# A change to a kernel

A Trainium2 kernel in Tile. Each change is traced through the code before it is run; then its result is given, and at the end why.

## The inputs

From the reference program:

~~~python
D_MODEL = 1024
BATCH = 1
SEQ = 256
DEPTH = 2
HEAD_DIM = 64
N_HEADS = D_MODEL // HEAD_DIM
N_KV_HEADS = 4
GROUP = N_HEADS // N_KV_HEADS
ROPE_THETA = 10000.0
RMS_EPS = 1e-6
NEG_INF = -1e30
POS_INF = 1e30
IDX_HEADS = 8
IDX_DIM = HEAD_DIM
DSA_TOPK = 256
DSA_Q_BLOCK = 128
CMP_LEN = 32
CMP_STRIDE = 16
CMP_HIDDEN = 256
SLC_LEN = 64
SLC_TOPN = 16
WINDOW = 512
NSA_Q_BLOCK = 64
N_NSA_BRANCH = 3
D_FF = 256 * ((8 * D_MODEL // 3 + 255) // 256)
N_EXPERTS = 8
TOP_K_EXPERTS = 2
D_FF_EXPERT = 7 * D_MODEL // 2
N_A_LAYERS = max(1, DEPTH // 2)
N_B_LAYERS = DEPTH - N_A_LAYERS
N_DENSE_LAYERS = (DEPTH + 1) // 2
N_MOE_LAYERS = DEPTH // 2
A_WIDTHS = (N_HEADS * HEAD_DIM, N_KV_HEADS * HEAD_DIM, N_KV_HEADS * HEAD_DIM, IDX_HEADS * IDX_DIM, IDX_DIM, IDX_HEADS)
A_IN = sum(A_WIDTHS)
B_IN = N_HEADS * HEAD_DIM + N_NSA_BRANCH * N_HEADS
KV_WIDTH = 2 * N_NSA_BRANCH * N_KV_HEADS * HEAD_DIM
kernel_name = 'yoco_dsa_nsa_adaln_moe_trunk'
F32 = jnp.float32
~~~

The reference program's inputs, by name, type and shape:

~~~text
x: float32 [1, 256, 1024]
c: float32 [1, 1024]
positions: int32 [1, 256]
attn_gain: float32 [2, 1024]
ffn_gain: float32 [2, 1024]
w_ada: float32 [2, 1024, 6144]
b_ada: float32 [2, 6144]
a_w_in: float32 [1, 1024, 2120]
a_w_out: float32 [1, 1024, 1024]
b_w_q: float32 [1, 1024, 1072]
b_w_out: float32 [1, 1024, 1024]
kv_gain: float32 [1024]
w_kv_ada: float32 [1024, 2048]
b_kv_ada: float32 [2048]
w_kv: float32 [1024, 1536]
cmp_pe_k: float32 [32, 64]
cmp_w1_k: float32 [2048, 256]
cmp_w2_k: float32 [256, 64]
cmp_pe_v: float32 [32, 64]
cmp_w1_v: float32 [2048, 256]
cmp_w2_v: float32 [256, 64]
ffn_w_gate: float32 [1, 1024, 2816]
ffn_w_up: float32 [1, 1024, 2816]
ffn_w_down: float32 [1, 2816, 1024]
moe_w_router: float32 [1, 1024, 8]
moe_w_gate: float32 [1, 8, 1024, 3584]
moe_w_up: float32 [1, 8, 1024, 3584]
moe_w_down: float32 [1, 8, 3584, 1024]
final_gain: float32 [1024]
~~~

## The kernel

This version passes the check below. Parts that the changes do not touch are left out, as marked.

~~~python
from contextlib import ExitStack
import numpy as np
import concourse.bass as bass
import concourse.tile as tile
from concourse import mybir
from concourse.masks import make_identity
from concourse._compat import with_exitstack
F32 = mybir.dt.float32
F32R = mybir.dt.float32r
BF16 = mybir.dt.bfloat16
I32 = mybir.dt.int32
U32 = mybir.dt.uint32
AF = mybir.ActivationFunctionType
ALU = mybir.AluOpType
AX = mybir.AxisListType
PSUM = bass.MemoryType.PSUM
D = 1024
SEQ = 256
NT = 2
NH = 16
NKV = 4
GRP = 4
HD = 64
IDXH = 8
TOPK = 64
NCMP = 15
DFF = 2816
NE = 8
DFFE = 3584
# ... lines 30 to 36 stand in the diff
    0x3c23d70a, 0x3bf5b9b0, 0x3bb8449c, 0x3b8a2e77, 0x3b4f3e38, 0x3b1b690d, 0x3ae91528, 0x3aaec98e,
    0x3a83126f, 0x3a44948c, 0x3a136a16, 0x39dd1725, 0x39a5cb60, 0x3978a815, 0x393a7753, 0x390bd472],
    dtype=np.uint32).view(np.float32).reshape(1, 32)
@with_exitstack
def trunk(ctx: ExitStack, tc: tile.TileContext, I, out, dbg=None):
    nc = tc.nc
    V, S, G, T = nc.vector, nc.scalar, nc.gpsimd, nc.tensor
    dbg = dbg or {}
    def dump(name, ap):
        if name in dbg:
            nc.sync.dma_start(dbg[name], ap)
    const = ctx.enter_context(tc.tile_pool(name="const", bufs=1))
    small = ctx.enter_context(tc.tile_pool(name="small", bufs=3))
    psum = ctx.enter_context(tc.tile_pool(name="ps", bufs=1, space=PSUM))
    hlp = ctx.enter_context(tc.tile_pool(name="hl", bufs=4))
    rawp = ctx.enter_context(tc.tile_pool(name="raw", bufs=8))
    xrp = ctx.enter_context(tc.tile_pool(name="xr", bufs=1))
    phA = ctx.enter_context(ExitStack())
    vec = phA.enter_context(tc.tile_pool(name="vec", bufs=1))
    up = phA.enter_context(tc.tile_pool(name="up", bufs=1))
    stAda = ExitStack()
    adap = stAda.enter_context(tc.tile_pool(name="ada", bufs=1))
    once, ring = [], [lambda: rawp.tile([128, 2048], F32, name="raw")]
    def raw_tile():
        if once:
            return once.pop(0)()
        ring.append(ring.pop(0))
        return ring[-1]()
    def ps_mm():
        return psum.tile([128, 512], F32, name="mm", bufs=4)
    def ps_tp():
        return psum.tile([128, 512], F32, name="tp", bufs=2)
    def ps_y():
        return psum.tile([128, 512], F32, name="y", bufs=2)
    ccol = const.tile([128, 8], F32, name="ccol")
    nc.sync.dma_start(ccol, I["c"].rearrange("o (p j) -> (o p) j", j=8))
    cact = const.tile([128, 8], F32, name="cact")
    S.activation(cact, ccol, AF.Silu)
    identF = const.tile([128, 128], F32, name="identF")
    make_identity(nc, identF)
    identB = const.tile([128, 128], BF16, name="identB")
    make_identity(nc, identB)
    onesF = const.tile([128, 128], F32, name="onesF")
    G.memset(onesF, 1.0)
# ... lines 81 to 88 left out
    x_src = I["x"].rearrange("o (t p) d -> p (o t) d", p=128)
    vrow = adap.tile([40, 128], F32, name="vrow")
    nc.scalar.dma_start(vrow[0:16], I["attn_gain"].rearrange("l (k p) -> (l k) p", p=128))
    nc.scalar.dma_start(vrow[16:32], I["ffn_gain"].rearrange("l (k p) -> (l k) p", p=128))
    nc.scalar.dma_start(vrow[32:40], I["kv_gain"].rearrange("(k p) -> k p", p=128))
    brow = adap.tile([112, 128], F32, name="brow")
    nc.scalar.dma_start(brow[0:96], I["b_ada"].rearrange("l (k p) -> (l k) p", p=128))
    nc.scalar.dma_start(brow[96:112], I["b_kv_ada"].rearrange("(k p) -> k p", p=128))
    prow = const.tile([2, 128], I32, name="prow")
    nc.scalar.dma_start(prow, I["positions"].rearrange("o (t p) -> (o t) p", p=128))
    invb = const.tile([128, 32], F32, name="invb")
    inv = I["inv_freq"]
    nc.scalar.dma_start(invb, bass.AP(tensor=inv.tensor, offset=inv.offset, ap=[[0, 128], [1, 32]]))
    cb = const.tile([128, 256], F32, name="cb")
    G.memset(cb, 0.0)
    G.affine_select(cb[:, 128:256], cb[:, 128:256], pattern=[[-1, 128]], compare_op=ALU.is_ge, fill=NEG,
                    base=0, channel_multiplier=1)
    cbB = const.tile([128, 256], BF16, name="cbB")
    V.tensor_copy(cbB, cb)
    tp = ps_tp()
    T.transpose(tp[:, 0:40], vrow, identF[:40, :40])
    gcol = const.tile([128, 40], F32, name="gcol")
    V.tensor_copy(gcol, tp[:, 0:40])
    tp = ps_tp()
    T.transpose(tp[:, 0:112], brow, identF[:112, :112])
# ... lines 114 to 116 left out
    def zero_of(dep):
        zero = small.tile([128, 1], F32, name="hold", bufs=6)
        V.tensor_scalar(zero.bitcast(I32), dep.bitcast(I32), 0, None, op0=ALU.bitwise_and)
# ... lines 120 to 122 left out
    def hold_ada(dep):
        act[0] = small.tile([128, 8], F32, name="act", bufs=2)
        V.tensor_scalar(act[0], cact, zero_of(dep), None, op0=ALU.add)
    def ada(pool, w, col):
        acc = pool.tile([128, 1024], F32, name="acc", bufs=2)
        wv = w.rearrange("(p j) n -> p j n", j=8)
        for j0 in range(0, 8, 2):
            r = raw_tile().rearrange("p (j n) -> p j n", j=2)
            nc.sync.dma_start(r, wv[:, j0:j0 + 2, col:col + 1024])
            for j in range(2):
                cj = act[0][:, j0 + j:j0 + j + 1]
                if j0 + j == 0:
                    V.tensor_scalar(acc, r[:, j], cj, None, op0=ALU.mult)
                else:
                    V.scalar_tensor_tensor(acc, r[:, j], cj, acc, op0=ALU.mult, op1=ALU.add)
            yield acc
    def cols(acc, n):
        p = ps_tp()
        for k in range(n // 128):
            T.matmul(p[:, k:k + 1], acc[:, k * 128:(k + 1) * 128], onesF[:, 0:1], start=True, stop=True)
        return p[:, 0:n // 128]
    def as_shift(dst, p, b0):
        V.tensor_tensor(dst, p, b0, op=ALU.add)
    def as_scale(dst, p, b0, g):
        V.scalar_tensor_tensor(dst, p, 1.0, b0, op0=ALU.add, op1=ALU.add)
        V.tensor_tensor(dst, dst, g, op=ALU.mult)
    def to_cols(dst, b0, gain=None):
        def end(acc):
            p = cols(acc, 1024)
            if gain is None:
                as_shift(dst, p, bcol[:, b0:b0 + 8])
            else:
                as_scale(dst, p, bcol[:, b0:b0 + 8], gcol[:, gain:gain + 8])
        return end
    def bias_rows(name, l, col, pool):
        dst = pool.tile([128, D], F32, name=name)
        b = I["b_ada"]
        nc.sync.dma_start(dst, bass.AP(tensor=b.tensor, offset=b.offset + l * 6 * D + col, ap=[[0, 128], [1, D]]))
        return dst
    def to_rows(dst):
        def end(acc):
            for n in range(2):
                c = slice(n * 512, (n + 1) * 512)
                p = ps_tp()
                T.matmul(p, onesF, acc[:, c], start=True, stop=True)
                V.tensor_tensor(dst[:, c], dst[:, c], p, op=ALU.add)
        return end
    ada_jobs = []
    def ada_job(pool, w, col, end):
        def steps():
# ... lines 173 to 175 left out
        ada_jobs.append(steps())
    def fill(n=1):
        while n > 0 and ada_jobs:
# ... lines 179 to 181 left out
            except StopIteration:
                ada_jobs.pop(0)
    def ada_row(pool, w, col, end, bufs):
        wv = w.rearrange("(p j) n -> p j n", j=8)
        for n in range(2):
            p = ps_y()
            for j0 in (0, 4):
                r = raw_tile().rearrange("p (j n) -> p j n", j=4)
                nc.sync.dma_start(r, wv[:, j0:j0 + 4, col + n * 512:col + (n + 1) * 512])
                for j in range(4):
                    T.matmul(p[32 * j:32 * j + 32, :], cz[:, j0 + j], r[:, j], start=(j0 == 0),
# ... lines 193 to 195 left out
            S.copy(row, p)
            end(row, n)
    def row_to_cols(dst, b0, gain=None):
        def end(row, n):
            ns = slice(n * 4, n * 4 + 4)
            b = bcol[:, b0 + n * 4:b0 + n * 4 + 4]
            p = cols(row, 512)
            if gain is None:
                as_shift(dst[:, ns], p, b)
            else:
                as_scale(dst[:, ns], p, b, gcol[:, gain + n * 4:gain + n * 4 + 4])
        return end
    def row_to_rows(dst):
        def end(row, n):
            p = ps_tp()
            T.matmul(p, onesF, row, start=True, stop=True)
            c = slice(n * 512, (n + 1) * 512)
            V.tensor_tensor(dst[:, c], dst[:, c], p, op=ALU.add)
        return end
    def ada_pe(pool, w, col, end, bufs=2):
        ada_jobs.append(ada_row(pool, w, col, end, bufs))
# ... lines 217 to 222 left out
    def new_stats(after=None):
        zero = small.tile([128, 1], F32, name="zero", bufs=2)
        if after is None:
            G.memset(zero, 0.0)
        else:
            V.tensor_scalar(zero.bitcast(I32), after.bitcast(I32), 0, None, op0=ALU.bitwise_and)
        S.activation(zero, zero, AF.Sqrt)
        stats.append((small.tile([128, NT, 2], F32, name="ss", bufs=2), zero))
    def stat(t, n):
        ss, zero = stats[-1]
        junk = small.tile([128, 512], BF16, name="junk", bufs=1)
        S.activation(junk, h[:, t, n * 512:(n + 1) * 512], AF.Square, bias=zero, accum_out=ss[:, t, n:n + 1])
    def rstd(t, rs):
        ss = stats[-1][0]
        V.tensor_tensor(rs, ss[:, t, 0:1], ss[:, t, 1:2], op=ALU.add)
        V.tensor_scalar(rs, rs, 1.0 / D, EPS, op0=ALU.mult, op1=ALU.add)
        S.activation(rs, rs, AF.Sqrt)
        V.reciprocal(rs, rs)
    def rms(n=0, jobs=False):
        xr = xrp.tile([128, 2048], F32, name="xr").rearrange("p (t d) -> p t d", t=NT)
        res = []
        for t in range(NT):
            rs = small.tile([128, 1], F32, name="rs", bufs=4)
            rstd(t, rs)
            V.tensor_scalar(xr[:, t], h[:, t], rs, None, op0=ALU.mult)
            res.append(xr[:, t])
# ... lines 249 to 253 left out
    def split(hi, lo, src, zero=None, zhi=None):
        if zhi is None:
            S.copy(hi, src)
        else:
            S.activation(hi, src, AF.Identity, bias=zhi)
        if zero is None:
            V.tensor_tensor(lo, src, hi.bitcast(F32), op=ALU.subtract)
        else:
            V.scalar_tensor_tensor(lo, src, zero, hi.bitcast(F32), op0=ALU.add, op1=ALU.subtract)
    def new_u():
        return up.tile([128, 8, SEQ], F32R, name="uh"), up.tile([128, 8, SEQ], F32R, name="ul")
    def mod_T(xn, Ac, Bc, u=None, kks=range(4)):
        uh, ul = u or new_u()
        for kk in kks:
            p = ps_tp()
            for i in range(2):
                k = kk * 2 + i
                for t in range(NT):
                    T.transpose(p[:, i * 256 + t * 128:i * 256 + (t + 1) * 128], xn[t][:, k * 128:(k + 1) * 128], identF)
            for i in range(2):
                k = kk * 2 + i
                pk = p[:, i * 256:(i + 1) * 256]
                u = small.tile([128, SEQ], F32, name="u", bufs=2)
# ... lines 277 to 280 left out
    def stream(src, K, n, fills=0):
        sv = src.rearrange("(k p) n -> p k n", p=128)
        step = min(K, 4 if 256 < n < 512 else 2048 // n)
        for k in range(0, K, step):
            kn = min(step, K - k)
            rv = raw_tile()[:, 0:kn * n].rearrange("p (k n) -> p k n", k=kn)
            nc.sync.dma_start(rv, sv[:, k:k + kn])
            fill(fills)
            yield k, kn, rv
    HLW = 1024
    def split_parts(rv, kk, n):
        step = max(1, HLW // n)
        for k in range(0, kk, step):
            kn = min(step, kk - k)
            wh = hlp.tile([128, HLW], F32R, name="wh")
            wl = hlp.tile([128, HLW], F32R, name="wl")
            whv = wh[:, 0:kn * n].rearrange("p (k n) -> p k n", k=kn)
            wlv = wl[:, 0:kn * n].rearrange("p (k n) -> p k n", k=kn)
            split(whv, wlv, rv[:, k:k + kn], *(wait.pop(0) if wait else ()))
            for i in range(kn):
                yield k + i, whv[:, i], wlv[:, i]
    def parts(src, K, n, fills=0):
        for k0, kk, rv in stream(src, K, n, fills):
            for k, wh, wl in split_parts(rv, kk, n):
                yield k0 + k, wh, wl
    def mm3(dst, xh, xl, wh, wl, start, stop):
        T.matmul(dst, xh, wh, start=start, stop=False)
        T.matmul(dst, xl, wh, start=False, stop=False)
        T.matmul(dst, xh, wl, start=False, stop=stop)
    def proj(uh, ul, src, n, K=8, fills=0, tail=0):
        pt = [ps_mm() for _ in range(NT)]
        held = []
        for k, wh, wl in parts(src, K, n, fills):
# ... lines 314 to 321 left out
    def rope(ps, t, nh, dst, pool, dup=False, w=512):
# ... lines 323 to 339 left out
    def transposes(srcs):
        p = ps_tp()
        for i, s in enumerate(srcs):
            T.transpose(p[:, i * 128:(i + 1) * 128], s, identF)
        return p
# ... lines 345 to 368 left out
    V.tensor_scalar(red, red, MAGIC, None, op0=ALU.add)
    V.tensor_scalar(red, red, MAGIC, None, op0=ALU.subtract)
# ... lines 371 to 388 left out
    for q in range(2):
        p = ps_y()
        for j0 in range(0, 8, 2):
            r = raw_tile().rearrange("p (i j n) -> p i j n", i=2, j=2)
            for i in range(2):
                c0 = 1024 * (1 - i) + q * 512
# ... lines 395 to 417 left out
        for (c0, n), pt in zip(IDXC, pts):
            src = w_in[q * 512:(q + 1) * 512, c0:c0 + n]
            for k, wh, wl in parts(src, 4, n):
                for t in range(NT):
                    s = slice(t * 128, (t + 1) * 128)
                    k8 = q * 4 + k
# ... lines 424 to 427 left out
    ap_ = stA.enter_context(tc.tile_pool(name="attA", bufs=1))
# ... lines 429 to 469 left out
    for t in range(NT):
        rk = ap_.tile([128, 512], F32, name="rq", bufs=3)
# ... lines 472 to 495 left out
    Af1, Bf1 = column("Af1"), column("Bf1")
# ... lines 497 to 500 left out
    for t in range(NT):
        nk = (t + 1) * 128
        ts = slice(t * 128, (t + 1) * 128)
        for gg in range(2):
            po = ps_y()
            for g in (gg * 2, gg * 2 + 1):
# ... lines 507 to 514 left out
                for i in range(2):
                    mx = small.tile([128, 2], F32, name="mx")
# ... lines 517 to 535 left out
            gs = slice(gg * 4, gg * 4 + 4)
# ... lines 537 to 548 left out
    def gated(pool, pg, pu, n, sgb=2):
        sg = pool.tile([128, 512], F32, name="sg", bufs=sgb)
        S.activation(sg[:, 0:n], pg[:, 0:n], AF.Silu)
        V.tensor_tensor(sg[:, 0:n], sg[:, 0:n], pu[:, 0:n], op=ALU.mult)
        return sg
    def hidden_T(th, tl, sg, n):
        p = transposes([sg[:, i * 128:(i + 1) * 128] for i in range(n // 128)])
        pv = p[:, 0:n].rearrange("p (i t) -> p i t", t=128)
        kb = n // 128
        S.copy(th[:, 0:kb], pv)
        V.tensor_tensor(tl[:, 0:kb], pv, th[:, 0:kb].bitcast(F32), op=ALU.subtract)
        return th, tl
    stF = ExitStack()
    fp = stF.enter_context(tc.tile_pool(name="ffn", bufs=1))
# ... lines 563 to 577 left out
    def ffn_down(blocks, ht, last=False):
        c0 = blocks[0][0]
# ... lines 580 to 584 left out
        if not ff:
            ff.append(fp.tile([128, 2048], F32, name="ff").rearrange("p (t d) -> p t d", t=NT))
        for nn in range(2):
            c = slice(nn * 512, (nn + 1) * 512)
            py = [ps_y() for _ in range(NT)]
            held = []
            for k, wh, wl in parts(wd[c0:c0 + kb * 128, nn * 512:(nn + 1) * 512], kb, 512, fills=1):
# ... lines 592 to 594 left out
                for t in range(NT):
                    for k_, wh_, wl_ in held:
                        th, tl = ht[k_ // 4][t]
# ... lines 598 to 607 left out
    pend, ht = [], []
    for c0, n in chunks:
        pg = proj(uh, ul, wg[:, c0:c0 + n], n, fills=1)
        for b in pend[len(ht):]:
            ht.append(ffn_T(b))
        pu = proj(uh, ul, wu[:, c0:c0 + n], n, fills=1)
        cur = (c0, n, [gated(fp, pg[t], pu[t], n, 6) for t in range(NT)])
        if len(pend) == 2:
            ffn_down(pend, ht)
            pend, ht = [], []
# ... lines 618 to 626 left out
    bp = stB.enter_context(tc.tile_pool(name="attB", bufs=1))
    stC = ExitStack()
    cmp_ = stC.enter_context(tc.tile_pool(name="cmpB", bufs=1))
# ... lines 630 to 642 left out
    gf1 = bias_rows("gf1", 1, 5120, const)
# ... lines 644 to 663 left out
    for t in range(NT):
        rk = bp.tile([128, 512], F32, name="rq", bufs=2)
        rope(pt[t][:, 0:256], t, 4, rk, bp, dup=True)
        rv = bp.tile([128, 512], F32, name="rq", bufs=2)
        S.copy(rv.rearrange("p (n u d) -> p n u d", n=4, u=2),
               pt[t][:, 256:512].rearrange("p (n d) -> p n d", d=HD)[:, :, None, :].to_broadcast([128, 4, 2, HD]))
        for kt, src in zip(KT2, (rk, rv)):
# ... lines 671 to 677 left out
    for br in range(2):
        pt = proj(kh, kl, w_kv[:, (br + 1) * 512:(br + 2) * 512], 512, fills=1)
        for t in range(NT):
            rk = bp.tile([128, 512], F32, name="rq", bufs=2)
            rope(pt[t][:, 0:256], t, 4, rk, bp, dup=True)
            S.copy(vB[:, t, br], pt[t][:, 256:512])
            p = transposes([rk[:, i * 128:(i + 1) * 128] for i in range(4)])
            S.copy(kT[:, :, br, t * 128:(t + 1) * 128], p.rearrange("p (i t) -> p i t", i=4))
    Xs = []
    for kt, sfx in zip(KT2, "kv"):
        X = cmp_.tile([128, 16, NKV, NCMP], F32, name="X", bufs=2)
        pe_ = peT[sfx]
        for a in range(2):
            src = kt[:, :, 16 * a:16 * a + 240].rearrange("p g (n b u) -> p b g n u", n=15, b=8)
            for b in range(8):
                V.tensor_scalar(X[:, a * 8 + b], src[:, b, :, :, 0], pe_[:, a * 8 + b:a * 8 + b + 1], None, op0=ALU.add)
        Xs.append(X)
    ph = ps_mm()
    w1s = [stream(I["cmp_w1_" + sfx], 16, 256, fills=1) for sfx in "kv"]
    for pieces in zip(*w1s):
        j0, jn, _ = pieces[0]
        for j in range(j0, j0 + jn):
            for i, (X, (_, _, rv)) in enumerate(zip(Xs, pieces)):
                T.matmul(ph[64 * i:64 * i + 60, 0:256], X[:, j].rearrange("p g n -> p (g n)"), rv[:, j - j0],
# ... lines 702 to 708 left out
    for i, hr in enumerate(hid):
        p = ps_tp()
        ident = identF[64 * i:64 * i + 60, 64 * i:64 * i + 60]
        for cbk in range(2):
            T.transpose(p[:, cbk * 64:cbk * 64 + 60], hr[:, cbk * 128:(cbk + 1) * 128], ident)
# ... lines 714 to 717 left out
        hidT.append(hd)
    p = ps_tp()
    for cbk in range(2):
        T.matmul(p[:, 0:128], w2k[:, cbk].rearrange("p u d -> p (u d)"), hidT[0][:, cbk].rearrange("p g n -> p (g n)"),
# ... lines 722 to 727 left out
    p = ps_tp()
    for g in range(NKV):
        for cbk in range(2):
            hv = cmp_.tile([128, 4, 32], F32, name="hv", bufs=2)
            V.tensor_copy(hv, hidT[1][:, cbk, None, g, :].to_broadcast([128, 4, 32]))
            T.matmul(p[:, g * 64:(g + 1) * 64], hv.rearrange("p i n -> p (i n)"), w2v[:, cbk], start=(cbk == 0),
                     stop=(cbk == 1))
    for hi in range(4):
        rows = slice(hi * 32, hi * 32 + 32)
        V.tensor_copy(VCP[rows, :, hi // 2, (hi % 2) * 64:(hi % 2 + 1) * 64],
                      p[rows, 0:256].rearrange("p (g d) -> p g d", g=4))
    dump("vcp", VCP.rearrange("p g j m -> p (g j) m"))
    stC.close()
    cp = stB.enter_context(tc.tile_pool(name="cp", bufs=1))
    w_q = I["b_w_q"][0]
    sg = bp.tile([128, NT, NH, 3], F32, name="sgate")
# ... lines 744 to 747 left out
    for t in range(NT):
        G.affine_select(cbias[:, t], cbias[:, t], pattern=[[-16, NCMP]], compare_op=ALU.is_ge, fill=NEG,
                        base=t * 128 - 31, channel_multiplier=1)
    G.affine_select(valid[:, 0:1], valid[:, 0:1], pattern=[[0, 1]], compare_op=ALU.is_ge, fill=0.0, base=-31,
                    channel_multiplier=1)
    pcT = cp.tile([128, NKV, SEQ], F32, name="pcT")
    def compressed(gg, t, ps):
        ts = slice(t * 128, (t + 1) * 128)
        rs_ = slice(gg * 4, gg * 4 + 4)
        pp = [ps()[:, 0:60].rearrange("p (r n) -> p r n", r=4) for _ in range(2)]
        for r in range(4):
            pr = gg * 4 + r
            for i in range(2):
                hs = slice(i * 64, (i + 1) * 64)
                T.matmul(pp[i][:, r], qT[hs, pr, ts], kcT[hs, pr // 2], start=True, stop=True)
        s = cp.tile([128, 2, 4, NCMP], F32, name="scmp", bufs=2)
        for i in range(2):
            V.tensor_tensor(s[:, i], pp[i], cbias[:, t, None, :].to_broadcast([128, 4, NCMP]), op=ALU.add)
        sv = s.rearrange("p i r n -> p (i r) n")
        mx = small.tile([128, 8], F32, name="mx16", bufs=2)
        V.tensor_reduce(mx, sv, axis=AX.X, op=ALU.max)
        V.tensor_tensor(sv, sv, mx[:, :, None].to_broadcast([128, 8, NCMP]), op=ALU.subtract)
        S.activation(sv, sv, AF.Exp)
        sm = small.tile([128, 8], F32, name="sm16", bufs=2)
        V.tensor_reduce(sm, sv, axis=AX.X, op=ALU.add)
        rs = small.tile([128, 8], F32, name="rs16", bufs=2)
        V.reciprocal(rs, sm)
        rsv = rs.rearrange("p (i r) -> p i r", i=2)
        V.scalar_tensor_tensor(rsv, rsv, valid[:, t:t + 1],
                               sg[:, t].rearrange("p (r i) b -> p i r b", i=2)[:, :, rs_, 0], op0=ALU.mult, op1=ALU.mult)
        pc = cp.tile([128, 8, 32], F32, name="pc", bufs=2)
        G.memset(pc, 0.0)
        V.tensor_tensor(pc.rearrange("p (r i) n -> p i r n", i=2)[:, :, :, 0:15], s,
                        rsv[:, :, :, None].to_broadcast([128, 2, 4, NCMP]), op=ALU.mult)
        yield
        p = transposes([pc[:, g * 4:(g + 1) * 4].rearrange("p i n -> p (i n)") for g in range(2)])
        S.copy(pcT[:, gg * 2:gg * 2 + 2, ts], p[:, 0:256].rearrange("p (g q) -> p g q", g=2))
    for c0, n, nh in ((768, 304, 4), (0, 512, 8), (512, 256, 4)):
        pt = proj(uh, ul, w_q[:, c0:c0 + n], n, fills=1)
        for t in range(NT):
            if n == 304:
                gx = small.tile([128, 48], F32, name="gx")
                S.activation(gx, pt[t][:, 256:304], AF.Exp, scale=-1.0)
                V.tensor_scalar(gx, gx, 1.0, None, op0=ALU.add)
                V.reciprocal(sg[:, t].rearrange("p h b -> p (h b)"), gx)
# ... lines 793 to 795 left out
            S.activation(qT[:, c0 // 128:c0 // 128 + nh // 2, t * 128:(t + 1) * 128],
                         p[:, 0:nh * HD].rearrange("p (i t) -> p i t", t=128), AF.Copy, scale=0.125)
        if c0 == 0:
            first = compressed(0, 0, ps_y)
            next(first)
    next(first, None)
    ada_pe(bp, w_ada[1], 5120, row_to_rows(gf1), 1)
    drain()
    oh, ol = new_o(up)
    for gg in range(2):
        for t in range(NT):
            nk = (t + 1) * 128
            kbs = t + 1
            ts = slice(t * 128, (t + 1) * 128)
            po = ps_y()
            cnext = iter(()) if gg and t else compressed(gg or t, 1 - t, ps_mm)
            for g in (gg * 2, gg * 2 + 1):
                next(cnext, None)
                for j in range(2):
                    pr = g * 2 + j
                    c = ((g % 2) * 2 + j) * 128
                    pp = [ps_mm()[:, 0:2 * nk].rearrange("p (b k) -> p b k", b=2) for _ in range(2)]
                    for i in range(2):
                        hs = slice(i * 64, (i + 1) * 64)
                        T.matmul(pp[i], qT[hs, pr, ts], kT[hs, g, :, 0:nk], start=True, stop=False)
                    for i in range(2):
                        T.matmul(pp[i][:, :, nk - 128:nk], identB, cbB[:, None, 128:256].to_broadcast([128, 2, 128]),
                                 start=False, stop=True)
                    T.matmul(po[:, c:c + 128], VCP[:, g, j], pcT[:, g, ts], start=True, stop=False)
                    for i in range(2):
                        hd = pr * 2 + i
                        mx = small.tile([128, 2], F32, name="mx")
                        V.tensor_reduce(mx, pp[i], axis=AX.X, op=ALU.max, negate=True)
                        pe = cp.tile([128, 2, SEQ], F32, name="pe", bufs=3)
                        sm = small.tile([128, 2], F32, name="sm")
                        for b in range(2):
                            S.activation(pe[:, b, 0:nk], pp[i][:, b], AF.Exp, bias=mx[:, b:b + 1], accum_out=sm[:, b:b + 1])
                        rs = small.tile([128, 2], F32, name="rs2")
                        V.reciprocal(rs, sm)
                        V.tensor_tensor(rs, rs, sg[:, t, hd, 1:3], op=ALU.mult)
                        for b in range(2):
                            V.tensor_scalar(pe[:, b, 0:nk], pe[:, b, 0:nk], rs[:, b:b + 1], None, op0=ALU.mult)
                        p = transposes([pe[:, b, kb * 128:(kb + 1) * 128] for b in range(2) for kb in range(kbs)])
                        pT = cp.tile([128, 512], F32, name="pT", bufs=3)
                        S.copy(pT[:, 0:2 * nk], p[:, 0:2 * nk])
                        for b in range(2):
                            for kb in range(kbs):
                                o = (b * kbs + kb) * 128
                                T.matmul(po[i * 64:(i + 1) * 64, c:c + 128], vB[:, kb, b, g * 64:(g + 1) * 64],
                                         pT[:, o:o + 128], start=False, stop=(b == 1 and kb == t))
            pov = po.rearrange("p (i q) -> p i q", i=4)
            gs = slice(gg * 4, gg * 4 + 4)
            S.copy(oh[:, gs, ts], pov)
            V.tensor_tensor(ol[:, gs, ts], pov, oh[:, gs, ts].bitcast(F32), op=ALU.subtract)
    stB.close()
    raw2 = ctx.enter_context(tc.tile_pool(name="raw2", bufs=2, side="right"))
    mq = ctx.enter_context(tc.tile_pool(name="moeq", bufs=1, side="right"))
# ... lines 853 to 855 left out
    stP = ExitStack()
    pre = stP.enter_context(tc.tile_pool(name="pre", bufs=1, side="right"))
    xh = mq.tile([128, NT, D], F32R, name="xh")
    xl = mq.tile([128, NT, D], F32R, name="xl")
    io = mq.tile([128, 256], F32, name="iota")
    G.iota(io, pattern=[[1, 256]], base=1, channel_multiplier=0, allow_small_or_imprecise_dtypes=True)
    tri = mq.tile([128, 128], F32, name="tri")
    G.memset(tri, 1.0)
    G.affine_select(tri, tri, pattern=[[1, 128]], compare_op=ALU.is_ge, fill=0.0, base=0, channel_multiplier=-1)
    hT = pre.tile([128, 8, SEQ], F32, name="hT")
    rs = mq.tile([128, NT], F32, name="rsr")
    sel = mq.tile([128, NT, NE], F32, name="sel")
    gate = mq.tile([128, NT, NE], F32, name="egate")
    rk = mq.tile([128, NT, NE], F32, name="rk")
    lgp = [ps_y() for _ in range(NT)]
    pick2 = []
    def router(n):
        for t in range(NT):
            for k in range(n * 4, n * 4 + 4):
                T.matmul(lgp[t][:, 0:NE], hT[:, k, t * 128:(t + 1) * 128], wr[:, k], start=(k == 0), stop=(k == 7))
    def turned(t, n):
        ts = slice(t * 128, (t + 1) * 128)
        p = transposes([h[:, t, (n * 4 + i) * 128:(n * 4 + i + 1) * 128] for i in range(4)])
        (V.tensor_copy if t else S.copy)(hT[:, n * 4:n * 4 + 4, ts], p.rearrange("p (i q) -> p i q", i=4))
    def choose(t):
        lg = mq.tile([128, NE], F32, name="lg", bufs=2)
        V.scalar_tensor_tensor(lg, lgp[t][:, 0:NE], rs[:, t:t + 1], wrb, op0=ALU.mult, op1=ALU.add)
        if "lg" in dbg:
            nc.sync.dma_start(dbg["lg"][:, t], lg)
        m8 = small.tile([128, 8], F32, name="m8")
        V.max(m8, lg)
        ix = small.tile([128, 8], U32, name="ix")
        V.max_index(ix, m8, lg)
        ixf = small.tile([128, 2], F32, name="ixf")
        V.tensor_scalar(ixf, ix[:, 0:2], 1.0, None, op0=ALU.add)
        m0 = small.tile([128, NE], F32, name="m0")
        m1_ = small.tile([128, NE], F32, name="m1")
        V.tensor_scalar(m0, io[:, 0:NE], ixf[:, 0:1], None, op0=ALU.is_equal)
        V.tensor_scalar(m1_, io[:, 0:NE], ixf[:, 1:2], None, op0=ALU.is_equal)
        V.tensor_tensor(sel[:, t], m0, m1_, op=ALU.add)
        pick2.append((m8, m0, m1_))
        p = ps_tp()
        T.matmul(p[:, 0:NE], tri, sel[:, t], start=True, stop=(t == 0))
        if t == 1:
            T.matmul(p[:, 0:NE], onesF, sel[:, 0], start=False, stop=True)
        V.tensor_tensor(rk[:, t], p[:, 0:NE], sel[:, t], op=ALU.mult)
    new_stats(sm[:, 0:1])
    for n in range(2):
        pt = proj(oh, ol, I["b_w_out"][0][:, n * 512:(n + 1) * 512], 512, tail=4 * n)
        for t in range(NT):
            residual(pt[t], ga1, t, n)
            turned(t, n)
            if n == 1:
                rstd(t, rs[:, t:t + 1])
                S.activation(xh[:, t], h[:, t], AF.Copy, scale=rs[:, t:t + 1])
        router(n)
    first = zero_of(rs[:, 1:2])
    for t in range(NT):
        choose(t)
    def low():
        for t in range(NT):
            r = rs[:, t:t + 1]
            if t == 1:
                r = mq.tile([128, 1], F32, name="rs2")
                V.tensor_scalar(r, rs[:, t:t + 1], zero_of(rk[:, 1, 0:1]), None, op0=ALU.add)
            V.scalar_tensor_tensor(xl[:, t], h[:, t], r, xh[:, t].bitcast(F32), op0=ALU.mult, op1=ALU.subtract)
# ... lines 922 to 933 stand in the diff
            w = small.tile([128, 4], F32, name="w4")
            V.scalar_tensor_tensor(w[:, 0:1], m8[:, 1:2], zero, m8[:, 0:1], op0=ALU.add, op1=ALU.subtract)
            S.activation(w[:, 1:2], w[:, 0:1], AF.Exp)
            V.tensor_scalar(w[:, 0:1], w[:, 1:2], 1.0, None, op0=ALU.add)
            V.reciprocal(w[:, 2:3], w[:, 0:1])
# ... lines 939 to 970 stand in the diff
            for i in range(2):
                k = kk * 2 + i
# ... lines 973 to 1015 stand in the diff
    def late_room():
# ... lines 1017 to 1088 stand in the diff
        rstd(t, rs[:, t:t + 1])
    fgb = wide()[:, 0:1024]
# ... lines 1091 to 1098 stand in the diff
    o_dst = out.rearrange("o (t p) d -> p (o t) d", p=128)
    for n in range(2):
        c = slice(n * 512, (n + 1) * 512)
        for t in range(NT):
            V.scalar_tensor_tensor(h[:, t, c], h[:, t, c], rs[:, t:t + 1], fgb[:, c], op0=ALU.mult, op1=ALU.mult)
            nc.sync.dma_start(o_dst[:, t, c], h[:, t, c])
_INS = ['x', 'c', 'positions', 'attn_gain', 'ffn_gain', 'w_ada', 'b_ada', 'a_w_in', 'a_w_out', 'b_w_q', 'b_w_out',
        'kv_gain', 'w_kv_ada', 'b_kv_ada', 'w_kv', 'cmp_pe_k', 'cmp_w1_k', 'cmp_w2_k', 'cmp_pe_v', 'cmp_w1_v',
        'cmp_w2_v', 'ffn_w_gate', 'ffn_w_up', 'ffn_w_down', 'moe_w_router', 'moe_w_gate', 'moe_w_up', 'moe_w_down',
        'final_gain']
def kernel(**inputs):
    import concourse.bacc as bacc
    from concourse.bass_utils import run_bass_kernel_spmd
    nc = bacc.Bacc("TRN2", target_bir_lowering=False, num_devices=1)
    arrays, aps = {}, {}
    for name in _INS + ["inv_freq"]:
        a = INV_FREQ if name == "inv_freq" else np.ascontiguousarray(inputs[name])
        arrays["in_" + name] = a
        aps[name] = nc.dram_tensor("in_" + name, a.shape, mybir.dt.from_np(a.dtype), kind="ExternalInput").ap()
    out = nc.dram_tensor("out_0", (1, SEQ, D), F32, kind="ExternalOutput").ap()
    with tile.TileContext(nc) as tc:
        trunk(tc, aps, out)
    r = run_bass_kernel_spmd(nc, [arrays], core_ids=[0])
    return r.results[0]["out_0"]
~~~

## The check

Each version is built for the chip and then run in the instruction-level simulator with its race detector on. The run must end, and the outputs must be finite and agree with the reference within bounds. A version can fail by a data race, a semaphore race, a deadlock, NaN or inf, wrong values, a read of memory that it has not written, or a refusal by the build. The simulator fills memory that was never written with NaN and refuses most reads of bytes that still belong to an earlier tile. Tile gives a tile its slot at its first write; tiles of one tag take their slots in the order in which the code first writes them, while other ready work may be reordered; a deadlock over slots is found when the kernel is built. The race detector takes semaphore waits and drains, with what follows from them, as order. Queue order serves between TensorE's matmuls and transposes, except in the row-tile case below; on another engine it does not order a compute instruction's write after an earlier compute instruction's read, whatever the distance. It also counts as data races, when nothing orders them, two engines on one PSUM bank and 32-partition quadrant, reads included; two matmuls from different row tiles of one tiling mode into one bank and quadrant; and two Pool instructions in which different Q7 cores both read or both write the same 16 partitions, the cores being counted from each operand's start partition. A wait on an engine's compute instruction covers its earlier compute instructions. Most reads of SBUF or PSUM bytes last written under another tensor's name are refused, padding included.

## Change 1, to the kernel above

~~~diff
--- before.py
+++ after.py
@@ -30,7 +30,6 @@
 EPS = 1e-6
 NEG = -1e30
 SENT = -3e38
-CAP = 128
 INV_FREQ = np.array([
     0x3f800000, 0x3f3ff911, 0x3f0ff59a, 0x3ed7e89b, 0x3ea1e89b, 0x3e72d423, 0x3e361887, 0x3e088d77,
     0x3dcccccd, 0x3d99940d, 0x3d6655c2, 0x3d2cba15, 0x3d0186e3, 0x3cc2434f, 0x3c91ad39, 0x3c5a7bf2,
@@ -922,12 +921,12 @@
         hold((first, None), *[(zero_of(xl[:, 1, 0:1]), first)] * 3)
     dump("h2", h)
     phA.close()
+    stP.close()
     mp = ctx.enter_context(tc.tile_pool(name="moe", bufs=1))
     main, wide = ring[0], lambda: raw2.tile([128, 2048], F32, name="raw")
     once[:] = [main] * 2 + [lambda: raw3.tile([128, 2048], F32, name="raw")] + [main] * 6 + [wide] * 2 \
         + [lambda: xrp.tile([128, 2048], F32, name="xr"), lambda: latep.tile([128, 2048], F32, name="late")]
     ring[:] = [main] * 8 + [wide] * 2
-    stP.close()
     def gates(dep):
         zero = zero_of(dep)
         for t, (m8, m0, m1_) in enumerate(pick2):
@@ -939,32 +938,89 @@
             V.tensor_tensor(w[:, 3:4], w[:, 1:2], w[:, 2:3], op=ALU.mult)
             V.tensor_scalar(m0, m0, w[:, 2:3], None, op0=ALU.mult)
             V.scalar_tensor_tensor(gate[:, t], m1_, w[:, 3:4], m0, op0=ALU.mult, op1=ALU.add)
+    SLOTS = [128] * 4 + [64] * 4
+    ORDER = [0, 4, 1, 5, 2, 6, 3, 7]
+    rkS = mq.tile([128, NT, NE], F32, name="rkS")
+    gateS = mq.tile([128, NT, NE], F32, name="gateS")
+    place, over = {0: 0}, []
+    def rank():
+        p = ps_tp()
+        for t in range(NT):
+            T.matmul(p[:, 0:NE], onesF, sel[:, t], start=(t == 0), stop=(t == 1))
+        cnt = mp.tile([128, NE], F32, name="cnt", bufs=1)
+        V.tensor_copy(cnt, p[:, 0:NE])
+        key = mp.tile([128, NE], F32, name="key", bufs=1)
+        V.scalar_tensor_tensor(key, cnt, 8.0, io[:, 0:NE], op0=ALU.mult, op1=ALU.subtract)
+        V.tensor_scalar(key[:, 0:1], key[:, 0:1], 1e5, None, op0=ALU.add)
+        k8 = mp.tile([128, 8], F32, name="k8", bufs=1)
+        V.max(k8, key)
+        ix = mq.tile([128, 8], U32, name="place")
+        V.max_index(ix, k8, key)
+        ixf = mp.tile([128, NE], F32, name="ixp", bufs=1)
+        V.tensor_scalar(ixf, ix, 1.0, None, op0=ALU.add)
+        one = mp.tile([128, NE, NE], F32, name="one", bufs=1)
+        V.tensor_tensor(one, io[:, None, 0:NE].to_broadcast([128, NE, NE]),
+                        ixf[:, :, None].to_broadcast([128, NE, NE]), op=ALU.is_equal)
+        cS = mp.tile([128, NE], F32, name="cS", bufs=1)
+        for dst, src in ((cS, cnt), *[(d[:, t], x[:, t]) for d, x in ((rkS, rk), (gateS, gate)) for t in range(NT)]):
+            w = mp.tile([128, NE, NE], F32, name="byplace", bufs=2)
+            V.tensor_tensor(w, one, src[:, None, :].to_broadcast([128, NE, NE]), op=ALU.mult)
+            V.tensor_reduce(dst, w, axis=AX.X, op=ALU.add)
+        mx = mp.tile([128, 2], F32, name="cmax", bufs=1)
+        V.tensor_reduce(mx, cS.rearrange("p (u r) -> p u r", u=2), axis=AX.X, op=ALU.max)
+        V.tensor_scalar(mx[:, 1:2], mx[:, 1:2], 64.0, mx[:, 0:1], op0=ALU.add, op1=ALU.max)
+        cint = mq.tile([128, 1], I32, name="cint")
+        V.tensor_copy(cint, mx[:, 1:2])
+        over.append(cint)
+        return ix.bitcast(I32)
     def count():
-        p = ps_tp()
-        for t in range(NT):
-            T.matmul(p[:, 0:NE], onesF, sel[:, t], start=(t == 0), stop=(t == 1))
-        cmax = small.tile([128, 1], F32, name="cmax")
-        V.tensor_reduce(cmax, p[:, 0:NE], axis=AX.X, op=ALU.max)
-        cint = small.tile([128, 1], I32, name="cint")
-        V.tensor_copy(cint, cmax)
-        return nc.values_load(cint[0:1, 0:1], min_val=0, max_val=SEQ,
-                              skip_runtime_bounds_check_because="a count of 256 tokens")
-    turn_of = [0]
-    def slot_inputs():
-        i = turn_of[0] % 3
+        return nc.values_load(over[0][0:1, 0:1], min_val=0, max_val=512,
+                              skip_runtime_bounds_check_because="counts of 256 tokens")
+    def expert_of(r, ix):
+        if r not in place:
+            place[r] = nc.values_load(ix[0:1, r:r + 1], engines=(mybir.EngineType.SP,), min_val=0, max_val=NE - 1,
+                                      skip_runtime_bounds_check_because="an index among 8")
+    def weights(w, r):
+        e = place[r]
+        if isinstance(e, int):
+            return I[w][0, e]
+        return I[w][0][bass.ds(e, 1)].rearrange("o k n -> (o k) n")
+    turn_of = [0, 0]
+    def heavy_inputs():
         turn_of[0] += 1
-        e = xrp.tile([128, 2048], F32, name="xr") if i == 2 else mp.tile([128, 2048], F32, name=f"e{i}")
+        e = mp.tile([128, 2048], F32, name=f"e{turn_of[0] % 2}")
         return [e[:, j * 1024:(j + 1) * 1024].bitcast(F32R).rearrange("p (k c) -> p k c", k=8) for j in range(2)]
+    light_room = []
+    def light_part(i):
+        if not light_room:
+            light_room.append(xrp.tile([128, 2048], F32, name="xr"))
+            gfx = light_part(2)
+            V.tensor_copy(gfx[0:64], gf1[0:64, 0:512])
+            V.tensor_copy(gfx[64:128], gf1[64:128, 512:1024])
+        return light_room[0][:, i * 512:(i + 1) * 512]
+    def light_inputs():
+        turn_of[1] += 1
+        return light_part(turn_of[1] % 2).rearrange("p (k c) -> p k c", k=8)
     CHS = [(c, min(1024, DFFE - c)) for c in range(0, DFFE, 1024)]
     hid_pool, late = [], []
-    def pick(pair, base, got):
-        P = mp.tile([128, NT, 2, CAP], F32R, name="P", bufs=2)
-        for i in range(2):
-            for t in range(NT):
-                V.tensor_scalar(P[:, t, i], io[:, base:base + CAP], rk[:, t, pair * 2 + i:pair * 2 + i + 1], None,
+    def pick(heavy, light, ranks, bases, got):
+        P = mp.tile([128, NT, 256], F32R, name="P", bufs=2)
+        for t in range(NT):
+            if heavy is not None:
+                b = bases[heavy]
+                V.tensor_scalar(P[:, t, 0:128], io[:, b:b + 128], ranks[:, t, heavy:heavy + 1], None, op0=ALU.is_equal)
+            if light is not None:
+                b = bases[light]
+                V.tensor_scalar(P[:, t, 128:256].rearrange("p (u c) -> p u c", u=2),
+                                io[:, None, b:b + 64].to_broadcast([128, 2, 64]), ranks[:, t, light:light + 1], None,
                                 op0=ALU.is_equal)
-        ehl = [slot_inputs() for _ in range(2)]
-        got[pair] = P, ehl
+        if heavy is not None:
+            eh, el = heavy_inputs()
+            got[heavy] = P[:, :, 0:128], (eh, el)
+        if light is not None:
+            ex = light_inputs()
+            got[light] = P[:, :, 128:256], ex
+        a, z = 0 if heavy is not None else 128, 128 if light is None else 192
         for kk in range(4):
             yield
             p = ps_tp()
@@ -973,43 +1029,57 @@
                 n = 0
                 for xx in (xh, xl):
                     for t in range(NT):
-                        T.matmul(p[:, i * 256:(i + 1) * 256], xx[:, t, k * 128:(k + 1) * 128],
-                                 P[:, t].rearrange("p i c -> p (i c)"), start=(n == 0), stop=(n == 3))
+                        T.matmul(p[:, i * 256 + a:i * 256 + z], xx[:, t, k * 128:(k + 1) * 128], P[:, t, a:z],
+                                 start=(n == 0), stop=(n == 3))
                         n += 1
-                u = small.tile([128, SEQ], F32, name="u", bufs=2)
-                pk = p[:, i * 256:(i + 1) * 256]
-                a, b = Af1[:, k:k + 1], Bf1[:, k:k + 1]
-                if i == 0:
-                    S.activation(u, pk, AF.Identity, bias=b, scale=a)
-                else:
-                    V.tensor_scalar(u, pk, a, b, op0=ALU.mult, op1=ALU.add)
-                for q in range(2):
-                    qs = slice(q * CAP, (q + 1) * CAP)
-                    split(ehl[q][0][:, k], ehl[q][1][:, k], u[:, qs])
-    def hidden(e, c0, n, eh, el, between):
+            for i in range(2):
+                k = kk * 2 + i
+                c, b = Af1[:, k:k + 1], Bf1[:, k:k + 1]
+                if heavy is not None:
+                    u = small.tile([128, SEQ], F32, name="u", bufs=2)[:, 0:128]
+                    pk = p[:, i * 256:i * 256 + 128]
+                    if i == 0:
+                        S.activation(u, pk, AF.Identity, bias=b, scale=c)
+                    else:
+                        V.tensor_scalar(u, pk, c, b, op0=ALU.mult, op1=ALU.add)
+                    split(eh[:, k], el[:, k], u)
+                if light is not None:
+                    V.tensor_scalar(ex[:, k], p[:, i * 256 + 128:i * 256 + 192], c, b, op0=ALU.mult, op1=ALU.add)
+    def hidden(r, c0, n, x, between):
         pgu = []
         for w in ("moe_w_gate", "moe_w_up"):
-            pz = [ps_mm() for _ in range(n // 512)]
-            for k, wh, wl in parts(I[w][0, e][:, c0:c0 + n], 8, n):
-                for i, p in enumerate(pz):
-                    cs = slice(i * 512, (i + 1) * 512)
-                    mm3(p, eh[:, k], el[:, k], wh[:, cs], wl[:, cs], k == 0, k == 7)
-                if k % 2 and between:
-                    between.pop(0)()
+            src = weights(w, r)[:, c0:c0 + n]
+            if SLOTS[r] == 128:
+                pz = [ps_mm() for _ in range(n // 512)]
+                for k, wh, wl in parts(src, 8, n):
+                    for i, p in enumerate(pz):
+                        cs = slice(i * 512, (i + 1) * 512)
+                        mm3(p, x[0][:, k], x[1][:, k], wh[:, cs], wl[:, cs], k == 0, k == 7)
+                    if k % 2 and between:
+                        between.pop(0)()
+            else:
+                pz = [ps_mm()]
+                for k0, kn, rv in stream(src, 8, n):
+                    for k in range(k0, k0 + kn):
+                        for i in range(2):
+                            T.matmul(pz[0][64 * i:64 * i + 64, 0:n // 2], x[:, k], rv[:, k - k0, i * n // 2:(i + 1) * n // 2],
+                                     start=(k == 0), stop=(k == 7))
+                        if k % 2 and between:
+                            between.pop(0)()
             pgu.append(pz)
         if not hid_pool:
             st3.close()
             hid_pool.append(ctx.enter_context(tc.tile_pool(name="hid", bufs=1, side="right")))
-        return [gated(hid_pool[0], pg, pu, 512) for pg, pu in zip(*pgu)]
-    def slots(e, P):
+        return [gated(hid_pool[0], pg, pu, 512 if SLOTS[r] == 128 else n // 2) for pg, pu in zip(*pgu)]
+    def slots(r, P):
         PT = hid_pool[0].tile([128, NT, 128], F32R, name="PT", bufs=2)
         p = ps_tp()
         for t in range(NT):
-            T.transpose(p[:, t * 128:(t + 1) * 128], P[:, t, e % 2].bitcast(F32), identF)
+            T.transpose(p[:, t * 128:(t + 1) * 128], P[:, t].bitcast(F32), identF)
         S.copy(PT, p[:, 0:256].rearrange("p (t q) -> p t q", t=NT))
         p = ps_tp()
         for t in range(NT):
-            T.matmul(p[:, 0:1], P[:, t, e % 2].bitcast(F32), gate[:, t, e:e + 1], start=(t == 0), stop=(t == 1))
+            T.matmul(p[:, 0:1], P[:, t].bitcast(F32), gateS[:, t, r:r + 1], start=(t == 0), stop=(t == 1))
         gs = small.tile([128, 1], F32, name="gs", bufs=4)
         V.tensor_copy(gs, p[:, 0:1])
         return PT, gs
@@ -1017,72 +1087,97 @@
         if not late:
             late.append(latep.tile([128, 2048], F32, name="late"))
         return late[0]
-    def down(e, c0, n, tt, py):
-        for k, wh, wl in parts(I["moe_w_down"][0, e][c0:c0 + n], n // 128, 1024):
-            th, tl = tt[k // 4]
-            for nn in range(2):
-                cs = slice(nn * 512, (nn + 1) * 512)
-                mm3(py[nn], th[:, k % 4], tl[:, k % 4], wh[:, cs], wl[:, cs], c0 + k == 0, c0 + k * 128 + 128 == DFFE)
-    def back(py, PT, gs, last):
+    def turned_hidden(r, sg, n):
+        if SLOTS[r] == 128:
+            return hidden_T(*[hid_pool[0].tile([128, 4, 128], F32R, name=x, bufs=2) for x in ("th", "tl")], sg, 512)
+        p = transposes([sg[:, i * 128:(i + 1) * 128] for i in range(n // 256)])
+        lh = hid_pool[0].tile([128, 4, 128], F32, name="lh", tag="th", bufs=2)
+        S.copy(lh[:, 0:n // 256], p[:, 0:n // 2].rearrange("p (i t) -> p i t", t=128))
+        return lh
+    def down(r, c0, n, tt, py):
+        src = weights("moe_w_down", r)[c0:c0 + n]
+        if SLOTS[r] == 128:
+            for k, wh, wl in parts(src, n // 128, 1024):
+                th, tl = tt[k // 4]
+                for nn in range(2):
+                    cs = slice(nn * 512, (nn + 1) * 512)
+                    mm3(py[nn], th[:, k % 4], tl[:, k % 4], wh[:, cs], wl[:, cs], c0 + k == 0,
+                        c0 + k * 128 + 128 == DFFE)
+            return
+        for k0, kn, rv in stream(src, n // 128, 1024):
+            for k in range(k0, k0 + kn):
+                i, j = divmod(k, n // 256)
+                for nn in range(2):
+                    T.matmul(py[0][64 * nn:64 * nn + 64], tt[0][:, j, 64 * i:64 * i + 64],
+                             rv[:, k - k0, nn * 512:(nn + 1) * 512], start=(c0 + k == 0), stop=(c0 + k * 128 + 128 == DFFE))
+    def back(r, py, PT, gs, last):
+        light = SLOTS[r] == 64
         for nn in range(2):
             c = slice(nn * 512, (nn + 1) * 512)
-            yh, yl = (late_room()[:, i * 512:(i + 1) * 512].bitcast(F32R) for i in range(2))
-            V.scalar_tensor_tensor(py[nn], py[nn], gs, gf1[:, c], op0=ALU.mult, op1=ALU.mult)
-            split(yh, yl, py[nn])
+            rows = slice(64 * nn, 64 * nn + 64) if light else slice(0, 128)
+            if not (light and nn):
+                yh, yl = (late_room()[:, i * 512:(i + 1) * 512].bitcast(F32R) for i in range(2))
+                V.scalar_tensor_tensor(py[nn], py[nn], gs, light_part(2) if light else gf1[:, c], op0=ALU.mult, op1=ALU.mult)
+                split(yh, yl, py[nn])
             yield
             for t in range(NT):
                 p = ps_tp()
-                T.matmul(p, PT[:, t], yh, start=True, stop=False)
-                T.matmul(p, PT[:, t], yl, start=False, stop=True)
+                T.matmul(p, PT[rows, t], yh[rows], start=True, stop=False)
+                T.matmul(p, PT[rows, t], yl[rows], start=False, stop=True)
                 V.tensor_tensor(h[:, t, c], h[:, t, c], p, op=ALU.add)
                 if last:
                     stat(t, nn)
-    def experts(base, begin):
+    def experts(bases, first):
         got, at, py, ht = {}, {}, {}, {}
-        steps = pick(0, base, got)
+        steps = pick(0, None, rk if first else rkS, bases, got)
         next(steps)
-        if base == 0:
+        if first:
             low()
         for _ in steps:
             pass
-        begin(got[0][1][1][1][:, 7, 0:1])
+        if first:
+            gates(got[0][1][1][:, 7, 0:1])
+            ix = rank()
         nxt = iter(())
         between = []
-        def finish(e, c0, n):
+        def finish(r, c0, n):
             if c0 == 0:
-                py[e] = [ps_y() for _ in range(2)]
-            down(e, c0, n, ht.pop((e, c0)), py[e])
+                py[r] = [ps_y() for _ in range(SLOTS[r] // 64)]
+            down(r, c0, n, ht.pop((r, c0)), py[r])
         prev = None
-        for e in range(NE):
-            P, ehl = got[e // 2]
-            if e % 2 and e + 1 < NE:
-                nxt = pick(e // 2 + 1, base, got)
+        for at_, r in enumerate(ORDER):
+            if at_ % 2 == 0:
+                light, heavy = (*ORDER[at_ + 1:at_ + 3], None)[0:2]
+                nxt = pick(heavy, light, rkS, bases, got)
+            P, x = got[r]
             for c0, n in CHS:
-                sg = hidden(e, c0, n, *ehl[e % 2], between)
+                sg = hidden(r, c0, n, x, between)
                 while between:
                     between.pop(0)()
                 for _ in range(2):
                     next(nxt, None)
                 if c0 == 0:
-                    at[e] = slots(e, P)
+                    at[r] = slots(r, P)
+                    if first:
+                        for q in ORDER[at_ + 1:at_ + 2]:
+                            expert_of(q, ix)
                 if prev is not None:
                     finish(*prev)
                     if prev[1] + prev[2] == DFFE:
-                        steps = back(py[prev[0]], *at[prev[0]], False)
+                        steps = back(prev[0], py[prev[0]], *at[prev[0]], False)
                         next(steps)
                         between += [lambda: None, lambda: next(steps), lambda: next(steps, None)]
-                prev = e, c0, n
-                def turn(i, key=prev[:2], sg=sg):
-                    tt = [hid_pool[0].tile([128, 4, 128], F32R, name=n, bufs=2) for n in ("th", "tl")]
-                    ht.setdefault(key, []).append(hidden_T(*tt, sg[i], 512))
+                prev = r, c0, n
+                def turn(i, key=prev, sg=sg):
+                    ht.setdefault(key[:2], []).append(turned_hidden(key[0], sg[i], key[2]))
                 between[0:0] = [lambda i=i, turn=turn: turn(i) for i in range(len(sg))]
         new_stats(sg[-1][:, 0:1])
         while between:
             between.pop(0)()
         finish(*prev)
-        for _ in back(py[NE - 1], *at[NE - 1], True):
+        for _ in back(prev[0], py[prev[0]], *at[prev[0]], True):
             pass
-    experts(0, gates)
+    experts([0] * NE, True)
     most = count()
     rs = small.tile([128, NT], F32, name="rsf", bufs=1)
     for t in range(NT):
@@ -1091,8 +1186,8 @@
     ring[:] = [main]
     fg = I["final_gain"]
     nc.sync.dma_start(fgb, bass.AP(tensor=fg.tensor, offset=fg.offset, ap=[[0, 128], [1, D]]))
-    with tc.If(most > CAP):
-        experts(CAP, lambda dep: None)
+    with tc.If(most > 128):
+        experts(SLOTS, False)
         for t in range(NT):
             rstd(t, rs[:, t:t + 1])
     dump("h3", h)
~~~

### Trace

1. Hunks in order.
- `CAP` is removed.
- `stP.close()` moves above the opening of `mp`. The `once` list is unchanged: `[main] * 2`, `raw3`, `[main] * 6`, `[wide] * 2`, an `xr` tile from `xrp`, a `late` tile.
- New `SLOTS`, `ORDER`, `rkS`, `gateS` and `rank()`. It uses small tiles in `mp` and `mq`, one `tp` bank, and the DVE ops max and max_index.
- `count()` now loads from `over[0]`. `expert_of` and `weights` give run-time DRAM slices.
- `slot_inputs` becomes `heavy_inputs` (tags `e0`, `e1`) and `light_inputs`, which lives in one tile of tag `xr`, pool `xrp`, bufs=1.
- `pick` handles one heavy and one light expert. `P` is [128, 2, 256], bufs 2.
- `hidden`, `slots`, `turned_hidden`, `down` and `back` gain 64-slot branches with half-partition matmuls.
- `experts` walks `ORDER`. The guard becomes `most > 128`, with bases `SLOTS`.

2. `CAP`: the printed uses are all replaced (`pick`, the `If`). Python names close here.

3. `stP.close()`: `pre` holds `hT`, read last by `router(1)`, which is above. Tile's release orders any reuse after those matmuls. Nothing printed below reads `hT`; closed by the position of `router(n)`.

4. `rank()` values. `key = cnt*8 - (e+1)` is distinct for every expert, since e+1 spans 1..8. Adding 1e5 to column 0 puts expert 0 at place 0, matching `place = {0: 0}`. `max_index` gives indices 0..7, `ixf` is 1-based, and `io` starts at 1. `one[p, r, e]` multiplied by `src[:, None, :]` and summed over e gives values by place. `rank()` follows `gates(...)`, so `gate` is written before it is read. The partition-wise sum of `sel` through `onesF` is the same on every row, so row 0 serves `values_load`. The guard max(max of the first four, max of the last four + 64) > 128 is exactly "some expert exceeds its slots". Values are sound.

5. Light columns of `pick`. The column block 128:256 holds two copies of a 64-slot mask. The matmul takes `a:z`: 0:192 for both, 0:128 for heavy only, 128:192 for light only. `P` columns 192:256 are read only in `slots`, and the tensor_scalar over `(u c)` writes them. Nothing unwritten is read.

6. Light `hidden`. `pz[0][64 * i:64 * i + 64, 0:n // 2]` with K=128 uses one row tile and two column tiles. `start=(k == 0)` clears only quadrants 0-1 or 2-3. The Trainium skill's PSUM page says the zero region is the bank times the written quadrants, so the two groups do not clear each other. Rows 64i hold hidden columns i*n/2 onward. After transposing, block j has columns 64i for hidden block i*(n/256)+j, and `divmod(k, n // 256)` agrees (n=1024: k=5 gives i=1, j=1; n=512: k=3 gives i=1, j=1).

7. `back`, light: does the row tiling collide? nn=0 uses rows 0:64, nn=1 uses rows 64:128, each into its own `ps_tp()` tile. The third tile reuses the first one's bank, but only after the DVE add read it, and that add waited for the matmuls. So two row tiles in one bank are separated by a semaphore chain. Contents: rows 0:64 of `yh` are output columns 0:512, rows 64:128 columns 512:1024, and `gfx` is laid out the same way. Closed.

8. The `xr` tag. `xrp` is made with bufs=1, and two clients take a tile of tag `xr` in this part: the twelfth entry of `once`, and `light_room`. Which is first written first in code order?

In the old code `slot_inputs` reached `i == 2` in `pick(1, ...)`, started while e == 1. Expert 0 alone had by then pulled far more than 12 raw tiles, so the raw `xr` came first, was consumed by its splits and released.

9. The new order from the `experts(..., True)` call. `pick(0, None, ...)` calls only `heavy_inputs` and takes no `xr`. `low`, `gates` and `rank` call no `raw_tile`. At `at_ = 0`, `light, heavy = 4, 1`, and `nxt = pick(1, 4, ...)` is created but not yet run.

Chunk 0: `hidden(0, 0, 1024, ...)` streams gate and up. `step = min(8, 2048 // 1024) = 2`, so four raw tiles per matrix, eight in all. `once` indices 0..7 are popped.

Then `for _ in range(2): next(nxt, None)`. The first `next` runs to the first `yield`, which lies after `ex = light_inputs()`. `light_part` finds `light_room` empty, appends `xrp.tile(..., name="xr")` and writes it with `V.tensor_copy(gfx[0:64], gf1[0:64, 0:512])`. The light tile therefore is first written here, after eight raw tiles.

10. Chunk 1: `hidden(0, 1024, 1024, ...)` takes four tiles for the gate: indices 8 (main), 9 and 10 (wide), 11. Index 11 is `lambda: xrp.tile([128, 2048], F32, name="xr")`. Its first write is the DMA of rows k=6,7 of the second gate chunk of place 0. It is the second `xr` tile and must wait for the first one's slot.

11. When is the light tile released? Its release depends on all accessors. `light_part(turn_of[1] % 2)` fills parts 1, 0, 1, 0 for places 4, 5, 6, 7. Part 2 is read in every light `back`, the last of them being place 7's at the end of `experts`. Under the `If` it is accessed again, since `light_room` is not emptied.

12. Could those later accessors run without the raw `xr` DMA? Place 4's gate needs a `mm` tile. Tag `mm` has bufs=4. Chunk 1 of place 0 owns two for the gate, and these stay unfinished until k=7, which reads `wh`, `wl` split from the stuck raw tile. Later `mm` tiles are first written in code order and need those slots back: chunk 1's `up` takes the other two, and chunk 2's gate needs the stuck pair. So place 4's matmuls come behind chunk 1 of place 0. The cycle is: raw `xr` DMA → release of the light tile → `back` of place 7 → later `mm` tiles → chunk 1's gate at k=7 → raw `xr` DMA. Reordering of ready work cannot break it, because tag order fixes both the `xr` and the `mm` handover.

13. Does the `late` tile suffer the same? Index 12 is popped in chunk 1 as the first `up` tile; `late_room()` is first called in `back(0, ...)`, after chunk 3. The raw use comes first. Closed.

14. Remaining operands. The run-time `bass.ds(e, 1)` slice is 1 long, and merging `(o k)` keeps unit semantics; `values_load` is limited to SP, which issues the weight DMAs. `th` shares its tag with `lh` at equal size, 2 KiB. New space is about 1 KiB in `mp` plus some 170 bytes in `mq`; the total cannot be formed from the printed lines. Float32r matmuls on 64 rows in `back`: the Trainium skill does not say they are refused.

15. Weighing: the slot cycle on `xr` holds on every schedule and is independent of the data. Values and PSUM use otherwise traced clean. A space refusal cannot be seen. The forecast is that the build's scheduler finds no slot for the second `xr` tile and reports a deadlock.

Verdict before the run: it deadlocks (chance of passing: 4 in 100).

### Result

The version deadlocked.

~~~text
DeadlockException: Deadlock detected!
Tile xr_5815 (needed by I-5816, InstDMACopy from kernel.py::286) is waiting for a slot of tag 'xr' (without tag= or offset=, a tile's tag is its name) of pool 'xr' (bufs=1); all of that tag's slots are held by xr_5694.
Tile P_8637 (needed by I-8638, InstTensorScalarPtr from kernel.py::1011) is waiting for a slot of tag 'P' (without tag= or offset=, a tile's tag is its name) of pool 'moe' (bufs=2); all of that tag's slots are held by P_5688, P_7149.
Tile raw_6147 (needed by I-6148, InstDMACopy from kernel.py::286) is waiting for a slot of tag 'raw' (without tag= or offset=, a tile's tag is its name) of pool 'raw' (bufs=8); all of that tag's slots are held by raw_5861, raw_5883, raw_5905, raw_5973, raw_5995, raw_6017, raw_6039, raw_6063.
Tile raw_6350 (needed by I-6351, InstDMACopy from kernel.py::286) is waiting for a slot of tag 'raw' (without tag= or offset=, a tile's tag is its name) of pool 'raw2' (bufs=2); all of that tag's slots are held by raw_6094, raw_6125.
If the tiles on a line above must be live at the same time, raise bufs= for their tag or give some of them another tag.
  line 1214, in kernel: with tile.TileContext(nc) as tc:
~~~

## Trying a fix

Steps 9 to 12 found it: `xr_5694` is the light tile, `xr_5815` the twelfth `once` entry, written by I-5816. The `P` and both `raw` waits follow from it. With this one-slot tag and `pick` started where it is, the raw use must come first, hence within chunk 0's eight entries; moving it keeps every buffer.

~~~diff
--- before.py
+++ after.py
@@ -925,6 +925,7 @@
     mp = ctx.enter_context(tc.tile_pool(name="moe", bufs=1))
     main, wide = ring[0], lambda: raw2.tile([128, 2048], F32, name="raw")
-    once[:] = [main] * 2 + [lambda: raw3.tile([128, 2048], F32, name="raw")] + [main] * 6 + [wide] * 2 \
-        + [lambda: xrp.tile([128, 2048], F32, name="xr"), lambda: latep.tile([128, 2048], F32, name="late")]
+    once[:] = [main] * 2 + [lambda: raw3.tile([128, 2048], F32, name="raw"),
+                            lambda: xrp.tile([128, 2048], F32, name="xr")] \
+        + [main] * 6 + [wide] * 2 + [lambda: latep.tile([128, 2048], F32, name="late")]
     ring[:] = [main] * 8 + [wide] * 2
     def gates(dep):
~~~

The raw `xr` tile becomes the fourth gate tile of chunk 0. Its splits need nothing of `light_room`, so its slot frees for the light tile. `raw3` stays third, `late` thirteenth, and no space is added. The remaining risks are faults that the deadlock hid: the run-time weight slices, the half-partition matmuls and the accuracy of the plain fp32 light path. The printed lines show none of them to fail. Chance of passing: 80 in 100.

The patched version passed the check.

The run confirms that writing the raw `xr` tile before the light tile removes the cycle; the patched version was not run on a chip. All four waits are gone, though no run tested the `P` and `raw` lines apart. The patch cures the fault and gives up no buffer and no part of the change; only the places of entries 3 to 11 in `once` shift. `late` also has two clients, but its raw use already comes first.

## Why change 1 failed

The rule that decides the case is the stated Tile behaviour: tiles of one tag take their slots in the code order of their first writes, so a one-slot tag passes on only when its earlier tile is released. Before the change `slot_inputs` first took `xr` in `pick(1, ...)`, run in expert 1, after the raw `xr` tile had been consumed by its splits.

On a chip. The build stops while the instructions are being ordered, so no program exists and nothing reaches a chip.

The trace in hindsight. Steps 8 to 12 hold and decide it: the two clients of `xr`, eight raw tiles popped in chunk 0, entry 11 reached by the fourth gate tile of chunk 1, the light tile's late release, and the four `mm` slots that close the cycle. Step 1 overstates, since `slots` gains no 64-slot branch in the diff.

The patched version's pass answers step 14's doubts for the check: the space fits, and the 64-row float32r matmuls of `back` are accepted. Step 13's `late` order and step 7's row-tile reuse likewise raise no report. The space total rested on pools not printed in full.

To carry over. When a one-slot tag serves both a short-lived staging tile and a long-lived tile, count which is first written in code order; moving the short-lived one's first write ahead of the long-lived one's can remove a slot cycle.
